# A change to a kernel

A Trainium2 kernel in raw Bass. Each change is traced through the code before it is run; then its result is given, and at the end why.

## The inputs

From the reference program:

~~~python
D_MODEL = 1024
BATCH = 1
SEQ = 512
DEPTH = 2
GRID_W = 64
CTX_LEN = 256
NA_HEADS = 6
NA_DIM = 64
NA_WIN_ROWS = 8
NA_WIN_COLS = 16
MLA_HEADS = 4
MLA_Q_RANK = 256
MLA_KV_RANK = 128
MLA_NOPE = 128
MLA_ROPE = 64
MLA_V = 128
MLA_BLOCK = 128
SWA_HEADS = 6
SWA_KV_HEADS = 2
SWA_DIM = 64
SWA_WINDOW = 128
SWA_BLOCK = 128
N_EXPERTS = 16
EXPERT_FF = 1024
CAPACITY_FACTOR = 2
N_BRANCH = 3
ROPE_BASE = 10000.0
EPS = 1e-6
NA_W = NA_HEADS * NA_DIM
MLA_QK = MLA_NOPE + MLA_ROPE
MLA_W = MLA_HEADS * MLA_V
SWA_W = SWA_HEADS * SWA_DIM
SWA_KV_W = SWA_KV_HEADS * SWA_DIM
IN_SPLITS = (NA_W, NA_W, NA_W, MLA_Q_RANK, MLA_KV_RANK, MLA_ROPE, SWA_W, SWA_KV_W, SWA_KV_W, N_BRANCH * D_MODEL)
D_IN = sum(IN_SPLITS)
kernel_name = 'hybrid_na_mla_swa_ecmoe_dit'
_drawn_inputs = setup_inputs
def setup_inputs(seed: int = 0) -> dict:
    key = jax.random.key(seed)
    ks = jax.random.split(key, 32)
    L, D = DEPTH, D_MODEL
    def nrm(k, shape, scale):
        return jax.random.normal(k, shape, jnp.float32) * scale
    def gain(k, shape):
        return 1.0 + 0.1 * jax.random.normal(k, shape, jnp.float32)
    return {
        'x': nrm(ks[0], (BATCH, SEQ, D), 1.0),
        'c': nrm(ks[1], (BATCH, D), 1.0),
        'ctx': nrm(ks[2], (BATCH, CTX_LEN, D), 1.0),
        'c_ctx': nrm(ks[3], (D,), 1.0),
        'norm1_g': gain(ks[4], (L, D)),
        'norm2_g': gain(ks[5], (L, D)),
        'w_ada': nrm(ks[6], (L, D, 6 * D), 0.5 * D ** -0.5),
        'b_ada': nrm(ks[7], (L, 6 * D), 0.01),
        'w_in': nrm(ks[8], (L, D, D_IN), D ** -0.5),
        'na_q_g': gain(ks[9], (L, NA_DIM)),
        'na_k_g': gain(ks[10], (L, NA_DIM)),
        'na_rpb': nrm(ks[11], (L, NA_HEADS, 2 * NA_WIN_ROWS - 1, 2 * NA_WIN_COLS - 1), 0.5),
        'mla_q_norm': gain(ks[12], (L, MLA_Q_RANK)),
        'mla_w_uq': nrm(ks[13], (L, MLA_Q_RANK, MLA_HEADS * MLA_QK), MLA_Q_RANK ** -0.5),
        'mla_kv_norm': gain(ks[14], (L, MLA_KV_RANK)),
        'mla_w_ukv': nrm(ks[15], (L, MLA_KV_RANK, MLA_HEADS * (MLA_NOPE + MLA_V)), MLA_KV_RANK ** -0.5),
        'mla_q_g': gain(ks[16], (L, MLA_QK)),
        'mla_k_g': gain(ks[17], (L, MLA_QK)),
        'swa_q_g': gain(ks[18], (L, SWA_DIM)),
        'swa_k_g': gain(ks[19], (L, SWA_DIM)),
        'swa_sink': nrm(ks[20], (L, SWA_HEADS), 0.5),
        'w_na_o': nrm(ks[21], (L, NA_W, D), NA_W ** -0.5),
        'w_mla_o': nrm(ks[22], (L, MLA_W, D), MLA_W ** -0.5),
        'w_swa_o': nrm(ks[23], (L, SWA_W, D), SWA_W ** -0.5),
        'w_o': nrm(ks[24], (L, D, D), D ** -0.5),
        'router': nrm(ks[25], (L, D, N_EXPERTS), D ** -0.5),
        'w_gate': nrm(ks[26], (L, N_EXPERTS, D, EXPERT_FF), D ** -0.5),
        'w_up': nrm(ks[27], (L, N_EXPERTS, D, EXPERT_FF), D ** -0.5),
        'w_down': nrm(ks[28], (L, N_EXPERTS, EXPERT_FF, D), EXPERT_FF ** -0.5),
    }
def setup_inputs(seed=0):
    import zlib
    import numpy as np
    out = dict(_drawn_inputs(seed))
    spreads = {}
    factors = {'norm1_g': 6.546,
     'b_ada': 6.248,
     'na_q_g': 8.0,
     'na_k_g': 8.0,
     'na_rpb': 6.832,
     'mla_q_norm': 8.0,
     'mla_kv_norm': 8.0,
     'mla_q_g': 8.0,
     'mla_k_g': 8.0,
     'swa_q_g': 8.0,
     'swa_k_g': 8.0,
     'swa_sink': 8.0}
    for name, (base, spread) in spreads.items():
        noise = np.random.default_rng([zlib.crc32(name.encode()), seed]).standard_normal(out[name].shape)
        drawn = base * np.exp(spread * noise) if base else spread * noise
        out[name] = __import__('jax').numpy.asarray(drawn.astype(out[name].dtype))
    for name, factor in factors.items():
        out[name] = (out[name] * factor).astype(out[name].dtype)
    return out
~~~

## The kernel

This version passes the check below. Parts that the changes do not touch are left out, as marked.

~~~python
from contextlib import ExitStack
import numpy as np
import concourse.bass as bass
from concourse import mybir
F32, F32R = mybir.dt.float32, mybir.dt.float32r
ALU = mybir.AluOpType
ACT = mybir.ActivationFunctionType
AX = mybir.AxisListType
ds = bass.ds
P = 128
GRID_W = 64
NA_HEADS, NA_DIM, NA_WIN_COLS = 6, 64, 16
MLA_HEADS, MLA_Q_RANK, MLA_KV_RANK, MLA_NOPE, MLA_ROPE, MLA_V = 4, 256, 128, 128, 64, 128
MLA_QK = MLA_NOPE + MLA_ROPE
SWA_HEADS, SWA_KV_HEADS, SWA_DIM, SWA_WINDOW = 6, 2, 64, 128
N_EXPERTS, EXPERT_FF, CAPACITY_FACTOR = 16, 1024, 2
# ... lines 17 to 28 left out
GROUPS = [(C_NAQ, NA_W, False), (C_NAK, NA_W, True), (C_NAV, NA_W, True),
          (C_CQ, C_SQ - C_CQ, True), (C_SQ, C_SK - C_SQ, False), (C_SK, C_GL - C_SK, True)]
R_NA, R_SW, R_CQ, R_CKV, R_KR, N_STATS = 0, 12, 20, 21, 22, 23
class Chain:
    def __init__(self, eng, sem, base=0):
        self.eng, self.sem, self.base, self.n = eng, sem, base, 0
    def link(self, instruction):
        self.n += 1
        instruction.then_inc(self.sem, 1)
        self.eng.wait_ge(self.sem, self.base + self.n)
def constants(S, L):
    nt, nl = (S + L) // P, S // P
# ... lines 41 to 52 left out
    c0 = np.clip(col - NA_WIN_COLS // 2, 0, GRID_W - NA_WIN_COLS)
# ... lines 54 to 58 left out
    slot_of = np.stack([p % kl + 1, p % kc + 1], 1)
    return {n: np.ascontiguousarray(a, np.float32) for n, a in dict(
        ident=np.eye(P), cos=cos.reshape(P, -1), sin=sin.reshape(P, -1), band=band, colmask=colmask,
        slots=slots, slot_of=slot_of).items()}
def build(nc, x, c, ctx, c_ctx, norm1_g, norm2_g, w_ada, b_ada, w_in, na_q_g, na_k_g, na_rpb,
          mla_q_norm, mla_w_uq, mla_kv_norm, mla_w_ukv, mla_q_g, mla_k_g, swa_q_g, swa_k_g, swa_sink,
          w_na_o, w_mla_o, w_swa_o, w_o, router, w_gate, w_up, w_down, out, dbg=None, stop=None):
    _, S, D = x.shape
    L = ctx.shape[1]
    DEPTH = w_in.shape[0]
    T = S + L
    NT, NL = T // P, S // P
    KD = D // P
    NM = 6 * KD
    KL, KC = CAPACITY_FACTOR * S // N_EXPERTS, CAPACITY_FACTOR * L // N_EXPERTS
    MS = KL + KC
# ... lines 75 to 85 left out
    def sem(stack, name):
        nsem[0] += 1
        stack.sems.append(nc.alloc_semaphore(f"{name}_{nsem[0]}"))
        return stack.sems[-1]
    def sb(stack, name, shape, dtype=F32):
        nsem[0] += 1
        return stack.enter_context(nc.sbuf_tensor(f"{name}_{nsem[0]}", shape, dtype))
# ... lines 93 to 97 left out
    with top:
        xT = sb(top, "xT", [P, KD, T])
        ident = sb(top, "ident", [P, P])
# ... lines 101 to 107 left out
        ps = top.enter_context(nc.psum_tensor("ps", [P, 8, 512], F32))
# ... lines 109 to 225 left out
        def norm(n, hT, ctx_too, ahead=None):
            W = T if ctx_too else S
# ... lines 228 to 273 left out
        def projection(l, hT, proj, last_layer):
            NK, SLOTS = 2, 2
            with Scope() as st:
                h_hi, h_lo = (sb(st, f"h_{q}", [P, KD, T], F32R) for q in ("hi", "lo"))
                wbuf = [sb(st, f"w_in{s}", [P, NK, 448]) for s in range(SLOTS)]
                w_hi, w_lo = ([sb(st, f"w_in_{q}{s}", [P, NK, 448], F32R) for s in range(SLOTS)] for q in ("hi", "lo"))
# ... lines 280 to 283 left out
                multiplied, finished = sem(st, "proj_multiplied"), sem(st, "proj_finished")
# ... lines 285 to 298 left out
                def _(sp):
                    for n in range(N):
# ... lines 301 to 309 left out
                        c0, w, _ = GROUPS[g]
# ... lines 311 to 342 left out
                def keep(eng, copy, parity, g):
                    for j in range(done_by[g], done_by[g + 1]):
                        if j % 2 == parity:
                            c0, w, _ = GROUPS[g]
# ... lines 347 to 349 left out
                def _(dve):
                    for n in range(N):
# ... lines 352 to 359 left out
                        nc.vector.tensor_tensor(w_lo[n % SLOTS][:, :, 0:w], wbuf[n % SLOTS][:, :, 0:w],
                                                w_hi[n % SLOTS][:, :, 0:w].bitcast(F32), ALU.subtract).then_inc(w_lo_made, 1)
                    keep(dve, nc.vector.tensor_copy, 0, len(GROUPS) - 1)
                @block.scalar
                def _(act):
                    for n in range(N):
                        g, w = n // UG, GROUPS[n // UG][1]
                        if g == 0:
                            for k in range(n * NK, (n + 1) * NK):
                                nc.scalar.copy(h_hi[:, k, :], hT[:, k, :]).then_inc(h_hi_made, 1)
# ... lines 370 to 374 left out
                        nc.scalar.copy(w_hi[n % SLOTS][:, :, 0:w], wbuf[n % SLOTS][:, :, 0:w]).then_inc(w_hi_made, 1)
                    keep(act, nc.scalar.copy, 1, len(GROUPS) - 1)
        def statistics(proj, stat, last_layer, ahead):
            full = [(C_NAQ, 64, 12, R_NA), (C_CQ, 256, 1, R_CQ), (C_CKV, 128, 1, R_CKV), (C_KR, 64, 1, R_KR), (C_SQ, 64, 8, R_SW)]
            keys = [(C_NAK, 64, 6, R_NA + 6), (C_CKV, 128, 1, R_CKV), (C_KR, 64, 1, R_KR), (C_SK, 64, 2, R_SW + 6)]
            with Scope() as st:
# ... lines 381 to 398 left out
                def _(dve):
# ... lines 400 to 409 left out
                    for r0, r1, w in ((R_NA, R_CQ, 64), (R_CQ, R_CKV, 256), (R_CKV, R_KR, 128)):
                        nc.vector.tensor_scalar(stat[:, :, r0:r1], stat[:, :, r0:r1], 1.0 / w, EPS,
                                                ALU.mult, ALU.add).then_inc(ch, 1)
# ... lines 413 to 429 left out
        class Attention:
# ... lines 431 to 498 left out
            def dve_units(self, dve, i, chain, maximum, more_sum=None):
# ... lines 500 to 508 left out
                def divide(u):
# ... lines 510 to 519 left out
                    nc.vector.tensor_scalar(self.osb[:, self.tiles.index(t), hh * self.dv:(hh + 1) * self.dv],
                                            ps[:, 6 + u % 2, 0:self.dv], s[:, 1:2], None,
                                            ALU.mult).then_inc(self.divided, 1)
# ... lines 523 to 579 left out
        def neighbourhood(l, proj, stat, oT, bias, colmask, bl, last_layer):
            nq = NL if last_layer else NT
            keys_of = lambda t: list(range(NT)) if t < NL else list(range(NL, NT))
            with Scope() as st:
# ... lines 584 to 627 left out
                def _(dve):
                    dve.wait_ge(gl, 64)
                    nc.vector.tensor_scalar(gain[:, 0:1], gain[:, 0:1], NA_DIM ** -0.5, None, ALU.mult).then_inc(gained, 1)
                    STEPS = 2 * NL + a.U
                    with dve.Fori(0, NA_HEADS // 2) as i:
                        chain = Chain(dve, a.chain, i * STEPS)
                        dve.wait_ge(a.q_turned, 2 * i)
                        for n, (x, nt) in enumerate(((qst, nq), (kst, NT))):
                            nc.vector.tensor_tensor(x[:].rearrange("p t h d -> p t h d"),
                                                    proj[:, 0:nt, ds(n * NA_W + i * P, P)].rearrange("p t (h d) -> p t h d", d=64),
                                                    stat[:, 0:nt, ds(R_NA + 6 * n + 2 * i, 2)].unsqueeze(3).to_broadcast([P, nt, 2, 64]),
                                                    ALU.mult).then_inc(a.staged, 1)
# ... lines 640 to 664 left out
        def windowed(l, proj, stat, oT, last_layer):
            nq = NL if last_layer else NT
            G = SWA_HEADS // SWA_KV_HEADS
            near = lambda t: list(range(max(t - 1, 0), min(t + 2, NL)))
            keys_of = lambda t: (near(t) if t < NL else []) + list(range(NL, NT))
            with Scope() as st:
# ... lines 671 to 747 left out
                def _(act):
                    act.wait_ge(a.q_turned, 1)
                    nc.scalar.copy(kT[:, 0:S], ps[:, 4, 0:S])
                    nc.scalar.copy(kT[:, S:T], ps[:, 5, 0:L]).then_inc(a.qk_kept, 1)
# ... lines 752 to 760 left out
        def latent(l, proj, stat, oT, last_layer):
# ... lines 762 to 764 left out
            with Scope() as st:
# ... lines 766 to 850 left out
                def _(dve):
# ... lines 852 to 864 left out
                    for q in range(QC + 1):
                        dve.wait_ge(rt, q + 1)
                        b = 2 * (q % 2)
                        if q == QC or nq > NL:
                            nc.vector.tensor_scalar(cT_[:, q, S:T], ps[:, b + 1, 0:L], gain[:, 2 + q:3 + q], None, ALU.mult).then_inc(rk[1], 1)
# ... lines 870 to 872 left out
                    with dve.Fori(0, MLA_HEADS) as i:
# ... lines 874 to 887 left out
                        nc.vector.tensor_scalar(r2[:], r2[:], 1.0 / MLA_QK, EPS, ALU.mult, ALU.add).then_inc(root, 1)
# ... lines 889 to 893 left out
                        nc.vector.tensor_tensor(qst, qst, r2[:, 0, 0:nq].unsqueeze(2).to_broadcast([P, nq, MLA_QK]), ALU.mult).then_inc(a.staged, 1)
# ... lines 895 to 910 left out
                def _(act):
                    for q in range(QC + 1):
# ... lines 913 to 915 left out
                        nc.scalar.mul(cT_[:, q, 0:S], ps[:, 2 * (q % 2), 0:S], gain[:, 2 + q:3 + q]).then_inc(rk[0], 1)
# ... lines 917 to 933 left out
        def merge(l, hT, oT, mT, ctx_too):
            W = T if ctx_too else S
            rows = ((w_na_o, 0, 3), (w_mla_o, 6, 4), (w_swa_o, 3, 3))
            RAW, SPLIT = 3, 2
            with Scope() as st:
                h_hi, h_lo = (sb(st, f"hm_{q}", [P, KD, W], F32R) for q in ("hi", "lo"))
                wg = [sb(st, f"w_gates{s}", [P, KD, P]) for s in range(RAW)]
                w_hi, w_lo = ([sb(st, f"w_gates_{q}{s}", [P, KD, P], F32R) for s in range(SPLIT)] for q in ("hi", "lo"))
# ... lines 942 to 947 left out
                logits, ys, sigs, gated, ch = (sem(st, q) for q in ("logits", "branch_out", "gates", "gated", "merge_chain"))
# ... lines 949 to 953 left out
                def _(sp):
                    def load(i, u):
                        dc, b = units[u]
                        n = i * UN + u
                        c0 = i * 2 * P + dc * P
                        if b == 0:
                            if not isinstance(i, int):
                                sp.wait_ge(ys, n - 3)
                            for w, q0, nq in rows[:2]:
                                sp.dma_start(wy[dc][:, q0:q0 + nq], w[l].rearrange("(k p) n -> p k n", p=P)[:, :, ds(c0, P)]).then_inc(yl[dc], 16)
                            for g in range(2):
                                sp.dma_start(wy[dc][g * 64:(g + 1) * 64, 3:6],
                                             w_swa_o[l].rearrange("(g j d) n -> g d j n", g=2, d=64)[g][:, :, ds(c0, P)]).then_inc(yl[dc], 16)
                        if not isinstance(i, int) or u >= RAW:
                            sp.wait_ge(w_lo_made, n - RAW + 1)
                        sp.dma_start(wg[u % RAW][:], w_in[l].rearrange("(k p) n -> p k n", p=P)[:, :, ds(C_GL + b * D + c0, P)]).then_inc(gl[u % RAW], 16)
# ... lines 970 to 1001 left out
                def _(act):
                    for k in range(KD):
                        nc.scalar.copy(h_hi[:, k, :], hT[:, k, 0:W]).then_inc(h_hi_made, 1)
                    with act.Fori(0, NI) as i:
                        for u in range(UN):
# ... lines 1007 to 1009 left out
                            nc.scalar.copy(w_hi[u % SPLIT][:], wg[u % RAW][:]).then_inc(w_hi_made, 1)
# ... lines 1011 to 1016 left out
                def _(dve):
                    for k in range(KD):
                        dve.wait_ge(h_hi_made, k + 1)
                        nc.vector.tensor_tensor(h_lo[:, k, :], hT[:, k, 0:W], h_hi[:, k, :].bitcast(F32), ALU.subtract).then_inc(h_lo_made, 1)
                    STEPS = 4
                    with dve.Fori(0, NI) as i:
                        chain = Chain(dve, ch, i * STEPS)
                        def split(u):
                            dve.wait_ge(w_hi_made, i * UN + u + 1)
                            nc.vector.tensor_tensor(w_lo[u % SPLIT][:], wg[u % RAW][:], w_hi[u % SPLIT][:].bitcast(F32), ALU.subtract).then_inc(w_lo_made, 1)
                        def gate(u):
# ... lines 1028 to 1046 left out
        def output_projection(l, mT, ctx_too):
            W = T if ctx_too else S
            RAW, SPLIT = 3, 2
            with Scope() as st:
                m_hi, m_lo = (sb(st, f"m_{q}", [P, KD, W], F32R) for q in ("hi", "lo"))
                w = [sb(st, f"w_o{s}", [P, KD, P]) for s in range(RAW)]
                w_hi, w_lo = ([sb(st, f"w_o_{q}{s}", [P, KD, P], F32R) for s in range(SPLIT)] for q in ("hi", "lo"))
                wl = [sem(st, f"w_o_loaded{s}") for s in range(RAW)]
                m_hi_made, m_lo_made, w_hi_made, w_lo_made = (sem(st, "w_o_" + q) for q in ("m_hi", "m_lo", "w_hi", "w_lo"))
                multiplied, added = sem(st, "w_o_multiplied"), sem(st, "w_o_added")
# ... lines 1057 to 1064 left out
                def _(pe):
                    for d in range(KD):
                        if d >= 2:
                            pe.wait_ge(added, d - 1)
# ... lines 1069 to 1078 left out
                        mm.then_inc(multiplied, 1)
                @block.scalar
                def _(act):
                    def round_(d):
                        act.wait_ge(wl[d % RAW], 16 * (d // RAW + 1))
                        if d >= SPLIT:
                            act.wait_ge(multiplied, d - SPLIT + 1)
                        nc.scalar.copy(w_hi[d % SPLIT][:], w[d % RAW][:]).then_inc(w_hi_made, 1)
                    for k in range(KD):
                        nc.scalar.copy(m_hi[:, k, :], mT[:, k, 0:W]).then_inc(m_hi_made, 1)
# ... lines 1089 to 1093 left out
                def _(dve):
                    def add(d):
                        dve.wait_ge(multiplied, d + 1)
# ... lines 1097 to 1099 left out
                        last.then_inc(added, 1)
                    def split(d):
                        dve.wait_ge(w_hi_made, d + 1)
                        nc.vector.tensor_tensor(w_lo[d % SPLIT][:], w[d % RAW][:], w_hi[d % SPLIT][:].bitcast(F32), ALU.subtract).then_inc(w_lo_made, 1)
                    for k in range(KD):
                        dve.wait_ge(m_hi_made, k + 1)
                        nc.vector.tensor_tensor(m_lo[:, k, :], mT[:, k, 0:W], m_hi[:, k, :].bitcast(F32), ALU.subtract).then_inc(m_lo_made, 1)
                        if k in (3, 4):
                            split(k - 3)
                    for d in range(SPLIT, KD):
                        split(d)
# ... lines 1111 to 1122 stand in the diff
                zero = sb(st, "zero", [E, S])
                wl, lg, ch, ex, at, hk, ht, kept, pt, zs = (sem(st, q) for q in (
                    "router_loaded", "logits", "route_chain", "aff_exp", "aff_turned", "tokens_kept", "tokens_turned", "aff_kept", "pos_turned", "zeroed"))
                block = st.enter_context(nc.Block())
                @block.sync
# ... lines 1128 to 1131 left out
                def _(pool):
                    nc.gpsimd.memset(zero[:], 0.0).then_inc(zs, 1)
                    nc.gpsimd.memset(posm[:], 0.0).then_inc(zs, 1)
                @block.tensor
                def _(pe):
# ... lines 1137 to 1142 left out
                    def tokens(g):
                        if g >= 4:
                            pe.wait_ge(hk, g - 3)
                        t, half = g // 2, g % 2
                        for q in range(4):
                            k = 4 * half + q
                            mm = nc.tensor.transpose(ps[:, 2 + g % 4, q * P:(q + 1) * P], h2T[:, k, t * P:(t + 1) * P], ident[:])
# ... lines 1150 to 1152 left out
                    pe.wait_ge(ex, 2)
                    for t in range(nt):
                        mm = nc.tensor.transpose(ps[0:E, 6 + t // NL, (t % NL) * P:(t % NL + 1) * P], aff[:, t, :], ident[:])
                    mm.then_inc(at, 1)
                    for g in range(4, 2 * nt):
# ... lines 1158 to 1164 stand in the diff
                    act.wait_ge(ch, 2)
                    nc.scalar.activation(aff[:], aff[:], ACT.Exp).then_inc(ex, 1)
                    for g in range(2 * nt):
                        act.wait_ge(ht, g + 1)
                        nc.scalar.copy(h2[:, g // 2, (g % 2) * 512:(g % 2 + 1) * 512], ps[:, 2 + g % 4, :]).then_inc(hk, 1)
                @block.vector
                def _(dve):
                    chain = Chain(dve, ch)
                    dve.wait_ge(lg, 1)
                    raw = ps[:, 0, 0:nt * E].rearrange("p (t e) -> p t e", e=E)
                    chain.link(nc.vector.tensor_reduce(small[:, 0], raw, AX.X, ALU.max))
                    nc.vector.tensor_tensor(aff[:], raw, small[:, 0].unsqueeze(2).to_broadcast([P, nt, E]), ALU.subtract).then_inc(ch, 1)
# ... lines 1177 to 1180 left out
                    nc.vector.tensor_tensor(aff[:], aff[:], small[:, 1].unsqueeze(2).to_broadcast([P, nt, E]), ALU.mult).then_inc(ex, 1)
                    dve.wait_ge(at, 1)
                    for z, t0, m in streams(ctx_too):
                        last = nc.vector.tensor_copy(affT[:, t0:t0 + m], ps[0:E, 6 + z, 0:m])
                    chain.link(last)
                    dve.wait_ge(zs, 2)
                    for z, t0, m in streams(ctx_too):
                        cur, rest = affT[:, t0:t0 + m], left[:, t0:t0 + m]
                        chain.link(nc.vector.max(top8[:], cur))
                        chain.link(nc.vector.match_replace(rest, top8[:], cur, -1.0))
                        rounds = (KL, KC)[z] // 8 - 1
                        for _ in range(rounds):
# ... lines 1193 to 1201 stand in the diff
                    nc.vector.tensor_copy(posm[:, 0:nt, 0:E], ps[:, 0, 0:nt * E].rearrange("p (t e) -> p t e", e=E))
        class Ring:
            UNITS, SLOTS = 24, 6
            ORDER = [(s, j, kh) for s in range(2) for j in range(4) for kh in range(2)] + \
                    [(s, j, kh) for s in range(2) for j in range(4, 6) for kh in range(2)]
            def __init__(self, st):
                self.slot = [sb(st, f"w_expert{j}", [P, KD // 2, 512]) for j in range(self.SLOTS)]
                self.loaded = [sem(st, f"w_expert_loaded{j}") for j in range(self.SLOTS)]
            def load(self, sp, l, chunk, q):
                s, j, kh = self.ORDER[q % self.UNITS]
                w = (w_gate, w_up, w_gate, w_up, w_down, w_down)[j]
                half = (0, 0, 1, 1, 0, 1)[j]
# ... lines 1214 to 1220 stand in the diff
            zs_ = streams(ctx_too)
            KZ = (KL, KC)
# ... lines 1223 to 1256 stand in the diff
                    sp.dma_start(slot_of[:], const["slot_of"]).then_inc(consts, 16)
                    def load(i, q):
                        sp.wait_ge(w_lo_made, Q * i + q - ring.SLOTS + 1)
                        ring.load(sp, l, [2 * KD * i + c * KD // 2 for c in range(4)], q)
                    for q in range(ring.SLOTS, Q):
                        load(0, q)
                    with sp.Fori(1, NP) as i:
                        for q in range(Q):
                            load(i, q)
                @block.gpsimd
                def _(pool):
                    def prepare(i, end):
                        pool.wait_ge(spread, i)
                        for z, _, _ in zs_:
                            k, c0 = KZ[z], 2 * KL * z
# ... lines 1272 to 1276 left out
                def _(pe):
                    def gather(i, banks):
                        pe.wait_ge(one_hot, i + 1)
                        for b in banks:
                            if b >= 2:
                                pe.wait_ge(xg_hi_made, 4 * i + b - 1)
                                pe.wait_ge(xg_lo_made, 4 * i + b - 1)
                            for d in range(2):
                                chunk = ps[:, 4 + b % 2, d * 2 * M:(d + 1) * 2 * M].rearrange("p (e c) -> p e c", e=2)
                                for z, t0, m in zs_:
                                    for t in range(m // P):
# ... lines 1288 to 1293 stand in the diff
                        pe.wait_ge(hidden, 4 * i + 2 * s + 2)
                        for k in range(KD):
                            mm = nc.tensor.transpose(ps[:, 4 + k // 4, (k % 4) * M:(k % 4 + 1) * M], act_[s][:, k * P:(k + 1) * P], ident[0:M, 0:M])
                        mm.then_inc(turned, 1)
                    def unit(i, q):
                        s, j, kh = ring.ORDER[q]
                        n = Q * i + q
                        if q == 0:
                            pe.wait_ge(xg_hi_made, 4 * i + 4)
                            pe.wait_ge(xg_lo_made, 4 * i + 4)
                            pe.wait_ge(added, i * NS)
                        if s == 1 and j in (0, 2) and kh == 0:
                            pe.wait_ge(hidden, 4 * i + 1 + j // 2)
                        if j == 4 and kh == 0:
# ... lines 1308 to 1314 stand in the diff
                        pe.wait_ge(w_hi_made, n + 1)
                        for k in range(4):
                            nc.tensor.matmul(ps[0:M, b, :], x_hi[k], w_hi[q % AHEAD][:, k, :], start=(kh == 0 and k == 0), stop=False)
                            nc.tensor.matmul(ps[0:M, b, :], x_lo[k], w_hi[q % AHEAD][:, k, :], start=False, stop=False)
                        pe.wait_ge(w_lo_made, n + 1)
                        for k in range(4):
                            mm = nc.tensor.matmul(ps[0:M, b, :], x_hi[k], w_lo[q % AHEAD][:, k, :], start=False, stop=(kh == 1 and k == 3))
                        mm.then_inc(multiplied, 1)
                    def pair(i, end):
                        for q in range(Q):
                            unit(i, q)
                            if q == 13:
                                turn(i, 0)
                            if q == 17:
                                turn(i, 1)
                                pe.wait_ge(picked, i + 1)
# ... lines 1331 to 1338 stand in the diff
                                    pe.wait_ge(aT_hi_made, 4 * i + 4)
# ... lines 1340 to 1353 stand in the diff
                @block.vector
                def _(dve):
                    def split(i, q):
                        dve.wait_ge(w_hi_made, Q * i + q + 1)
                        nc.vector.tensor_tensor(w_lo[q % AHEAD][:], ring.slot[q % ring.SLOTS][:], w_hi[q % AHEAD][:].bitcast(F32),
                                                ALU.subtract).then_inc(w_lo_made, 1)
                    def one_hots(i):
                        for z, t0, m in zs_:
                            k = KZ[z]
                            for t in range(m // P):
                                last = nc.vector.tensor_tensor(oh[z][:, t], posm[:, t0 // P + t, ds(2 * i, 2)].unsqueeze(2).to_broadcast([P, 2, k]),
                                                               slots[:, 0:k].unsqueeze(1).to_broadcast([P, 2, k]), ALU.is_equal)
                        last.then_inc(one_hot, 1)
# ... lines 1367 to 1376 stand in the diff
                                dve.wait_ge(silued, 4 * i + 2 * s + h + 1)
# ... lines 1378 to 1387 stand in the diff
                            if q in (16, 20):
                                s = (q - 16) // 4
                                for b in range(2):
                                    dve.wait_ge(aT_hi_made, 4 * i + 2 * s + b + 1)
                                    c = slice(4 * b, 4 * b + 4)
                                    nc.vector.tensor_tensor(aT_lo[s][:, c].rearrange("p k m -> p (k m)"), ps[:, 4 + b, 0:4 * M],
                                                            aT_hi[s][:, c].rearrange("p k m -> p (k m)").bitcast(F32),
                                                            ALU.subtract).then_inc(aT_lo_made, 1)
                            if q == 12 and end > Q:
# ... lines 1397 to 1412 stand in the diff
                            add(i, n)
                    def add(i, n):
                        z, t0, m, d = order[n]
                        dve.wait_ge(scattered, i * NS + n + 1)
                        nc.vector.scalar_tensor_tensor(xT[:, d, t0:t0 + m], ps[:, n % 4, 0:m], modT[:, 5 * KD + d, z:z + 1],
                                                       xT[:, d, t0:t0 + m], ALU.mult, ALU.add).then_inc(added, 1)
# ... lines 1419 to 1422 left out
                    rest(0, range(4))
                    pairs(dve, pair)
                @block.scalar
                def _(act):
                    def round_(i, q):
                        act.wait_ge(ring.loaded[q % ring.SLOTS], 16 * (Q // ring.SLOTS * i + q // ring.SLOTS + 1))
                        if q >= AHEAD:
                            act.wait_ge(multiplied, Q * i + q - AHEAD + 1)
                        nc.scalar.copy(w_hi[q % AHEAD][:], ring.slot[q % ring.SLOTS][:]).then_inc(w_hi_made, 1)
                    def gathered_hi(i, banks):
# ... lines 1433 to 1462 stand in the diff
                    pairs(act, pair)
        def store():
            with Scope() as st:
                rows = sb(st, "out_rows", [P, NL, D])
# ... lines 1467 to 1477 left out
                def keep(eng, copy, parity):
                    for t in range(NL):
                        eng.wait_ge(turned, 2 * t + parity + 1)
                        copy(rows[:, t, parity * 512:(parity + 1) * 512], ps[:, (2 * t + parity) % 4, :]).then_inc(kept[parity], 1)
# ... lines 1482 to 1495 left out
        for l in range(DEPTH):
            last = l == DEPTH - 1
            modulation(l)
            with Scope() as mixed:
                mT = None
                with Scope() as mixers:
# ... lines 1502 to 1516 left out
                    mT = sb(mixers, "mT", [P, KD, T])
                    merge(l, hT, oT, mT, not last)
                    output_projection(l, mT, not last)
            with Scope() as moe:
                nt = NL if last else NT
# ... lines 1522 to 1533 stand in the diff
        "w_na_o", "w_mla_o", "w_swa_o", "w_o", "router", "w_gate", "w_up", "w_down"]
def kernel(**inputs):
    import numpy as _np
    import concourse.bacc as _bacc
# ... lines 1538 to 1548 left out
~~~

## The check

Each version is built for the chip and then run in the instruction-level simulator with its race detector on. The run must end, and the outputs must be finite and agree with the reference within bounds. A version can fail by a data race, a semaphore race, a deadlock, NaN or inf, wrong values, a read of memory that it has not written, or a refusal by the build. The simulator fills memory that was never written with NaN and refuses most reads of bytes that still belong to an earlier tile.

## Change 1, to the kernel above

~~~diff
--- before.py
+++ after.py
@@ -1111,12 +1111,13 @@
                         add(d - SPLIT)
                     for d in range(KD - SPLIT, KD):
                         add(d)
-        def route(l, h2T, h2, posm, posT, affT, ctx_too):
+        def route(l, h2T, h2, aff, posm, posT, ctx_too):
             nt = NT if ctx_too else NL
             E = N_EXPERTS
             with Scope() as st:
                 wr = sb(st, "router", [P, KD, E])
-                aff = sb(st, "affinity", [P, nt, E])
+                affT = sb(st, "affinity_by_expert", [E, T])
+                count = sb(st, "slot_count", [E, T])
                 small = sb(st, "route_small", [P, 2, nt])
                 left = sb(st, "left", [E, T])
                 top8 = sb(st, "top8", [E, 8])
@@ -1158,7 +1159,7 @@
                         tokens(g)
                     pe.wait_ge(pt, 1)
                     for t in range(nt):
-                        mm = nc.tensor.transpose(ps[:, 0, t * E:(t + 1) * E], posT[:, t * P:(t + 1) * P], ident[0:E, 0:E])
+                        mm = nc.tensor.transpose(ps[:, 0, t * E:(t + 1) * E], posT[:, t * P:(t + 1) * P].bitcast(F32), ident[0:E, 0:E])
                     mm.then_inc(at, 1)
                 @block.scalar
                 def _(act):
@@ -1193,9 +1194,8 @@
                             chain.link(nc.vector.max(top8[:], rest))
                             chain.link(nc.vector.match_replace(rest, top8[:], rest, -1.0))
                         chain.link(nc.vector.tensor_tensor(rest, rest, cur, ALU.not_equal))
-                        p_ = posT[:, t0:t0 + m]
-                        chain.link(nc.vector.tensor_tensor_scan(p_, rest, zero[:, 0:m], 0.0, ALU.add, ALU.add))
-                        last = nc.vector.tensor_tensor(p_, p_, rest, ALU.mult)
+                        chain.link(nc.vector.tensor_tensor_scan(count[:, t0:t0 + m], rest, zero[:, 0:m], 0.0, ALU.add, ALU.add))
+                        last = nc.vector.tensor_tensor(posT[:, t0:t0 + m], count[:, t0:t0 + m], rest, ALU.mult)
                         chain.link(last)
                     nc.vector.tensor_copy(small[:, 0, 0:1], small[:, 1, 0:1]).then_inc(pt, 1)
                     dve.wait_ge(at, 2)
@@ -1214,7 +1214,7 @@
                 src = w[l].rearrange("e (k p) n -> p (e k) n", p=P)
                 sp.dma_start(self.slot[q % self.SLOTS][:], src[:, ds(chunk[2 * s + kh], KD // 2), half * 512:(half + 1) * 512])\
                     .then_inc(self.loaded[q % self.SLOTS], 16)
-        def experts(l, ring, h2, posm, posT, affT, ctx_too):
+        def experts(l, ring, h2, aff, posm, posT, ctx_too):
             E = N_EXPERTS
             M = MS if ctx_too else KL
             W = T if ctx_too else S
@@ -1223,34 +1223,30 @@
             Q, AHEAD = ring.UNITS, 3
             with Scope() as st:
                 slots, slot_of = sb(st, "slots", [P, KL]), sb(st, "slot_of", [P, 2])
-                sel = sb(st, "pick_pair", [E, 2 * MS])
+                sel = sb(st, "pick_pair", [E, 2 * MS], F32R)
                 w_hi, w_lo = ([sb(st, f"w_{q}{s}", [P, KD // 2, 512], F32R) for s in range(AHEAD)] for q in ("hi", "lo"))
                 oh = [sb(st, f"one_hot{z}", [P, (S, L)[z] // P, 2, KZ[z]]) for z, _, _ in zs_]
                 xg_hi, xg_lo = (sb(st, f"gathered_{q}", [P, KD, 2, M], F32R) for q in ("hi", "lo"))
                 act_ = [sb(st, f"hidden{s}", [M, FF]) for s in range(2)]
                 aT_hi, aT_lo = ([sb(st, f"hidden_T_{q}{s}", [P, FF // P, M], F32R) for s in range(2)] for q in ("hi", "lo"))
-                Y = [sb(st, f"expert_out{z}", [2 * KZ[z], D]) for z, _, _ in zs_]
-                affb = sb(st, "affinity_rows", [P, W])
-                G = sb(st, "scatter", [P, W])
+                y_hi, y_lo = ([sb(st, f"expert_out_{q}{z}", [2 * KZ[z], D], F32R) for z, _, _ in zs_] for q in ("hi", "lo"))
+                gate, gate_next = sb(st, "gate", [P, 2]), sb(st, "gate_next", [P, 2])
+                G = sb(st, "scatter", [P, W], F32R)
                 consts, picked, one_hot, gathered = (sem(st, "moe_" + q) for q in ("consts_loaded", "picked", "one_hot", "gathered"))
                 xg_hi_made, xg_lo_made, w_hi_made, w_lo_made = (sem(st, "moe_" + q) for q in ("xg_hi", "xg_lo", "w_hi", "w_lo"))
                 multiplied, silued, hidden, turned = (sem(st, "moe_" + q) for q in ("multiplied", "silued", "hidden", "turned"))
-                aT_hi_made, aT_lo_made, y_act, y_dve = (sem(st, "moe_" + q) for q in ("aT_hi", "aT_lo", "y_act", "y_dve"))
-                spread, aff_copied, scatter, scattered, added = (sem(st, "moe_" + q) for q in ("spread", "aff_copied", "scatter", "scattered", "added"))
+                aT_hi_made, aT_lo_made, y_hi_made, y_lo_made = (sem(st, "moe_" + q) for q in ("aT_hi", "aT_lo", "y_hi", "y_lo"))
+                gates = sem(st, "moe_gates")
+                spread, scatter, scattered, added = (sem(st, "moe_" + q) for q in ("spread", "scatter", "scattered", "added"))
                 block = st.enter_context(nc.Block())
                 NP = E // 2
+                GATES = 4 * M
                 order = [(z, t0, m, d) for d in range(KD) for z, t0, m in zs_]
                 NS = len(order)
                 def pairs(eng, body):
                     with eng.Fori(0, NP - 1) as i:
                         body(i, Q + AHEAD)
                     body(NP - 1, Q)
-                def keep_down(eng, copy, i, s, h, signal):
-                    eng.wait_ge(multiplied, Q * i + 16 + 4 * s + 2 * h + 2)
-                    for z, _, _ in zs_:
-                        k, r0 = KZ[z], KL * z
-                        last = copy(Y[z][s * k:(s + 1) * k, h * 512:(h + 1) * 512], ps[r0:r0 + k, 6 + h, :])
-                    last.then_inc(signal, 1)
                 @block.sync
                 def _(sp):
                     sp.dma_start(slots[:], const["slots"]).then_inc(consts, 16)
@@ -1288,6 +1284,11 @@
                                         mm = nc.tensor.matmul(chunk[:, :, KL * z:KL * z + KZ[z]],
                                                               h2[:, t0 // P + t, (2 * b + d) * P:(2 * b + d + 1) * P], oh[z][:, t],
                                                               start=(t == 0), stop=(t == m // P - 1))
+                            if b == 3:
+                                for z, t0, m in zs_:
+                                    for t in range(m // P):
+                                        mm = nc.tensor.matmul(ps[0:2 * KZ[z], 5, GATES + 2 * z:GATES + 2 * z + 2], oh[z][:, t].rearrange("p e s -> p (e s)"),
+                                                              aff[:, t0 // P + t, ds(2 * i, 2)], start=(t == 0), stop=(t == m // P - 1))
                             mm.then_inc(gathered, 1)
                     def turn(i, s):
                         pe.wait_ge(consts, 32)
@@ -1308,7 +1309,7 @@
                             pe.wait_ge(aT_hi_made, 4 * i + 2 * s + 2)
                             pe.wait_ge(aT_lo_made, 4 * i + 2 * s + 2)
                         if s == 1 and j >= 4 and kh == 0:
-                            pe.wait_ge((y_act, y_dve)[j - 4], 2 * i + 1)
+                            pe.wait_ge(y_lo_made, 4 * i + j - 3)
                         b = j if j < 4 else j + 2
                         src = (xg_hi, xg_lo) if j < 4 else (aT_hi[s], aT_lo[s])
                         x_hi, x_lo = [[x[:, k, s, :] if j < 4 else x[:, k, :] for k in range(4 * kh, 4 * kh + 4)] for x in src]
@@ -1331,8 +1332,7 @@
                                 for z, t0, m in zs_:
                                     w = 2 * KZ[z]
                                     c0 = 2 * KL * z
-                                    nc.tensor.matmul(ps[0:w, 2 * z, 0:m], sel[:, c0:c0 + w], posT[:, t0:t0 + m], start=True, stop=True)
-                                    mm = nc.tensor.matmul(ps[0:w, 2 * z + 1, 0:m], sel[:, c0:c0 + w], affT[:, t0:t0 + m], start=True, stop=True)
+                                    mm = nc.tensor.matmul(ps[0:w, 2 * z, 0:m], sel[:, c0:c0 + w], posT[:, t0:t0 + m], start=True, stop=True)
                                 mm.then_inc(spread, 1)
                             if q in (19, 21) and end > Q:
                                 if q == 19:
@@ -1340,14 +1340,15 @@
                                     pe.wait_ge(aT_lo_made, 4 * i + 4)
                                 gather(i + 1, (0, 1) if q == 19 else (2, 3))
                         pe.wait_ge(scatter, i + 1)
-                        pe.wait_ge(y_act, 2 * i + 2)
                         for n, (z, t0, m, d) in enumerate(order):
-                            if n == NS // 2:
-                                pe.wait_ge(y_dve, 2 * i + 2)
+                            if n in (0, NS // 2):
+                                half = 2 * n // NS
+                                pe.wait_ge(y_lo_made, 4 * i + 3 + half)
                             if n >= 4:
                                 pe.wait_ge(added, i * NS + n - 3)
-                            nc.tensor.matmul(ps[:, n % 4, 0:m], Y[z][:, d * P:(d + 1) * P], G[0:2 * KZ[z], t0:t0 + m],
-                                             start=True, stop=True).then_inc(scattered, 1)
+                            g = G[0:2 * KZ[z], t0:t0 + m]
+                            nc.tensor.matmul(ps[:, n % 4, 0:m], y_hi[z][:, d * P:(d + 1) * P], g, start=True, stop=False)
+                            nc.tensor.matmul(ps[:, n % 4, 0:m], y_lo[z][:, d * P:(d + 1) * P], g, start=False, stop=True).then_inc(scattered, 1)
                     pe.wait_ge(consts, 32)
                     gather(0, range(4))
                     pairs(pe, pair)
@@ -1367,10 +1368,28 @@
                     def rest(i, banks):
                         for b in banks:
                             dve.wait_ge(xg_hi_made, 4 * i + b + 1)
+                            if b == 3:
+                                for z, _, _ in zs_:
+                                    for e in range(2):
+                                        r_ = slice(e * KZ[z], (e + 1) * KZ[z])
+                                        c = GATES + 2 * z + e
+                                        nc.vector.tensor_copy(gate_next[r_, z:z + 1], ps[r_, 5, c:c + 1])
                             x = xg_hi[:, 2 * b:2 * b + 2].rearrange("p k e m -> p (k e m)")
                             nc.vector.tensor_tensor(xg_lo[:, 2 * b:2 * b + 2].rearrange("p k e m -> p (k e m)"),
                                                     ps[:, 4 + b % 2, 0:4 * M], x.bitcast(F32), ALU.subtract).then_inc(xg_lo_made, 1)
+                    def down_lo(i, s, h):
+                        dve.wait_ge(gates, i + 1)
+                        dve.wait_ge(y_hi_made, 4 * i + 2 * s + h + 1)
+                        for z, _, _ in zs_:
+                            k, r0 = KZ[z], KL * z
+                            r_, c = slice(s * k, (s + 1) * k), slice(h * 512, (h + 1) * 512)
+                            last = nc.vector.scalar_tensor_tensor(y_lo[z][r_, c], ps[r0:r0 + k, 6 + h, :], gate[r_, z:z + 1],
+                                                                  y_hi[z][r_, c].bitcast(F32), ALU.mult, ALU.subtract)
+                        last.then_inc(y_lo_made, 1)
                     def pair(i, end):
+                        dve.wait_ge(xg_lo_made, 4 * i + 4)
+                        dve.wait_ge(y_lo_made, 4 * i)
+                        nc.vector.tensor_copy(gate[:], gate_next[:]).then_inc(gates, 1)
                         for q in range(AHEAD, end):
                             if q in (6, 10, 14, 18):
                                 s, h = (q - 6) // 8, (q - 6) // 4 % 2
@@ -1378,10 +1397,10 @@
                                 dve.wait_ge(multiplied, Q * i + q - 2)
                                 a_ = act_[s][:, h * 512:(h + 1) * 512]
                                 nc.vector.tensor_tensor(a_, a_, ps[0:M, 2 * h + 1, :], ALU.mult).then_inc(hidden, 1)
-                            if q == 22:
-                                keep_down(dve, nc.vector.tensor_copy, i, 0, 1, y_dve)
+                            if q in (21, 23, 25):
+                                down_lo(i, (q - 21) // 4, (q - 21) // 2 % 2)
                             if q == 26:
-                                keep_down(dve, nc.vector.tensor_copy, i, 1, 1, y_dve)
+                                down_lo(i, 1, 1)
                                 for n in range(4):
                                     add(i, n)
                             split(i, q)
@@ -1397,16 +1416,16 @@
                                 dve.wait_ge(gathered, 4 * i + 4)
                                 one_hots(i + 1)
                             if q == 21:
-                                dve.wait_ge(aff_copied, i + 1)
+                                dve.wait_ge(spread, i + 1)
                                 for z, t0, m in zs_:
                                     w = 2 * KZ[z]
-                                    last = nc.vector.scalar_tensor_tensor(G[0:w, t0:t0 + m], ps[0:w, 2 * z, 0:m], slot_of[0:w, z:z + 1],
-                                                                          affb[0:w, t0:t0 + m], ALU.is_equal, ALU.mult)
+                                    last = nc.vector.tensor_scalar(G[0:w, t0:t0 + m], ps[0:w, 2 * z, 0:m], slot_of[0:w, z:z + 1], None, ALU.is_equal)
                                 last.then_inc(scatter, 1)
                             if q in (22, 24) and end > Q:
                                 rest(i + 1, (0, 1) if q == 22 else (2, 3))
                         if end == Q:
-                            keep_down(dve, nc.vector.tensor_copy, i, 1, 1, y_dve)
+                            down_lo(i, 1, 0)
+                            down_lo(i, 1, 1)
                             for n in range(4):
                                 add(i, n)
                         for n in range(4, NS):
@@ -1433,30 +1452,33 @@
                         for b in banks:
                             act.wait_ge(gathered, 4 * i + b + 1)
                             nc.scalar.copy(xg_hi[:, 2 * b:2 * b + 2].rearrange("p k e m -> p (k e m)"), ps[:, 4 + b % 2, 0:4 * M]).then_inc(xg_hi_made, 1)
+                    def down_hi(i, s, h):
+                        act.wait_ge(multiplied, Q * i + 16 + 4 * s + 2 * h + 2)
+                        act.wait_ge(gates, i + 1)
+                        for z, _, _ in zs_:
+                            k, r0 = KZ[z], KL * z
+                            r_ = slice(s * k, (s + 1) * k)
+                            last = nc.scalar.mul(y_hi[z][r_, h * 512:(h + 1) * 512], ps[r0:r0 + k, 6 + h, :], gate[r_, z:z + 1])
+                        last.then_inc(y_hi_made, 1)
                     def pair(i, end):
                         for q in range(AHEAD, end):
                             if q in (4, 8, 12, 16):
                                 s, h = (q - 4) // 8, (q - 4) // 4 % 2
                                 act.wait_ge(multiplied, Q * i + q - 2)
                                 nc.scalar.activation(act_[s][:, h * 512:(h + 1) * 512], ps[0:M, 2 * h, :], ACT.Silu).then_inc(silued, 1)
-                            if q in (20, 24):
-                                keep_down(act, nc.scalar.copy, i, (q - 20) // 4, 0, y_act)
+                            if q in (20, 22, 24, 26):
+                                down_hi(i, (q - 20) // 4, (q - 20) // 2 % 2)
                             round_(i, q)
                             if q in (16, 20):
                                 s = (q - 16) // 4
                                 act.wait_ge(turned, 2 * i + s + 1)
                                 for b in range(2):
                                     nc.scalar.copy(aT_hi[s][:, 4 * b:4 * b + 4].rearrange("p k m -> p (k m)"), ps[:, 4 + b, 0:4 * M]).then_inc(aT_hi_made, 1)
-                            if q == 20:
-                                act.wait_ge(spread, i + 1)
-                                for z, t0, m in zs_:
-                                    w = 2 * KZ[z]
-                                    last = nc.scalar.copy(affb[0:w, t0:t0 + m], ps[0:w, 2 * z + 1, 0:m])
-                                last.then_inc(aff_copied, 1)
                             if q in (22, 24) and end > Q:
                                 gathered_hi(i + 1, (0, 1) if q == 22 else (2, 3))
                         if end == Q:
-                            keep_down(act, nc.scalar.copy, i, 1, 0, y_act)
+                            down_hi(i, 1, 0)
+                            down_hi(i, 1, 1)
                     for q in range(AHEAD):
                         round_(0, q)
                     gathered_hi(0, range(4))
@@ -1522,12 +1544,13 @@
                 ring = Ring(moe)
                 h2 = sb(moe, "h2", [P, nt, D])
                 posm = sb(moe, "slot_by_token", [P, nt, N_EXPERTS])
-                posT, affT = sb(moe, "slot_by_expert", [N_EXPERTS, T]), sb(moe, "affinity_by_expert", [N_EXPERTS, T])
+                posT = sb(moe, "slot_by_expert", [N_EXPERTS, T], F32R)
+                aff = sb(moe, "affinity", [P, nt, N_EXPERTS])
                 with Scope() as normed:
                     h2T = sb(normed, "h2T", [P, KD, T])
                     norm(1, h2T, not last, lambda sp: [ring.load(sp, l, (0, KD // 2), q) for q in range(ring.SLOTS)])
-                    route(l, h2T, h2, posm, posT, affT, not last)
-                experts(l, ring, h2, posm, posT, affT, not last)
+                    route(l, h2T, h2, aff, posm, posT, not last)
+                experts(l, ring, h2, aff, posm, posT, not last)
         store()
 _INS = ["x", "c", "ctx", "c_ctx", "norm1_g", "norm2_g", "w_ada", "b_ada", "w_in", "na_q_g", "na_k_g", "na_rpb",
         "mla_q_norm", "mla_w_uq", "mla_kv_norm", "mla_w_ukv", "mla_q_g", "mla_k_g", "swa_q_g", "swa_k_g", "swa_sink",
~~~

### Trace

1. Hunks in order.
 - `route`: `aff` becomes an argument; `affT` and a new `count` [16, 768] are local; `posT` is read through `bitcast(F32)`; the scan writes `count` and the product writes `posT`.
 - `experts` allocations: `sel`, `G` become F32R; `Y`, `affb` go; `y_hi`, `y_lo`, `gate`, `gate_next` [P, 2] come; semaphores `y_act`, `y_dve`, `aff_copied` give way to `y_hi_made`, `y_lo_made`, `gates`.
 - PE: gate matmuls into bank 5 from column `GATES`; the wait before banks 6 and 7 are reused; spread of `posT` only; scatter by `y_hi` and `y_lo`.
 - DVE: `gate_next` copies, `down_lo`, the `gate` copy, `G` as a comparison.
 - ACT: `down_hi`; the `affb` copy goes.
 - Allocation at the bottom: `posT` F32R, `aff` in `moe`.

2. Route. Does the new `count` link stay ordered? The scan is a `chain.link`, so the product that reads `count` waits for it. `posT` holds selected slot numbers up to 64 or zero, small integers. The transposes read it as F32 beside F32 `ident`. `aff` is finished by the multiplication that increments `ex`, and the transposes wait `ex` 2. `experts` reads it from another block after `route`. The added wait on the chain does not disturb the numbered `act.wait_ge(ch, 2)`, which comes earlier.

3. Space. Known bytes per partition in `experts` for layer 0: `xT` 24576, `ident` 512, ring 49152, `h2` 24576, `posm` 384, `posT` 3072, `aff` 384, `slots` and `slot_of` 264, `sel` 768, `w_hi/lo` 49152, `oh` 2560, `xg` 12288, `act_` 8192, `aT` 12288, the four y buffers 16384, gates 16, `G` 3072. The sum is 207640. The usable space is about 208 KiB, leaving about 5,200 before `modT` (384 if it holds 48 by 2 words) and other top buffers. The top allocations at 101 to 107 are left out, so the total cannot be closed. The change itself adds 8192 − 3072 − 3072 + 384 + 16 = 2448. No overflow is shown.

4. Gate matmuls. M = 96 gives `GATES` = 384; gather chunks use columns 0 to 383 of bank 5 and gates use 384 to 387. In the last layer M = 64 and columns 256, 257 are used. Does `start=True` spoil the b = 3 sums? The Trainium skill's PSUM page says the flag clears bits, not data, and both chunk groups are already stopped. The z = 0 gates finish before the z = 1 gates start, so no open group is broken. `oh[z][:, t]` is 128 or 64 columns wide and the output partitions match. `one_hots(i + 1)` waits `gathered` 4i + 4, whose increment is now on the last gate matmul.

5. Reading bank 5. `rest` waits `xg_hi_made` for b = 3 before the `gate_next` copies, so ACT has left that bank. PE returns to bank 5 in `turn`, after unit 0 waited `xg_lo_made` 4i + 4. That increment follows the gate copies on the FIFO Vector queue, so no collision appears.

6. Which bytes of `gate_next` are written? The only writer is `nc.vector.tensor_copy(gate_next[r_, z:z + 1], ps[r_, 5, c:c + 1])`.
 - z = 0, KZ = 64: e = 0 writes rows 0 to 63 and e = 1 writes 64 to 127 of column 0. Column 0 is complete.
 - z = 1, KZ = 32: e = 0 writes rows 0 to 31 and e = 1 writes 32 to 63 of column 1. Rows 64 to 127 of column 1 have no writer.
 - Last layer, `zs_` with one stream: column 1 has no writer at all.
 
 The reader is `nc.vector.tensor_copy(gate[:], gate_next[:])`, which takes all 128 rows and both columns. Could a left-out line initialise the buffer? `gate_next` is a new name; every line that uses it is an added line of the diff, and the unchanged left-out lines cannot name it. No memset covers it. So at the start of pair 0 of layer 0, on every schedule, the Vector engine reads 64 four-byte words that no instruction of this block wrote. They are either never written (NaN fill) or leftovers of an earlier tile at that address.

7. Does it matter downstream? `down_hi` and `down_lo` use `gate[r_, z:z + 1]` with `r_` in 0 to 63 for z = 1, so the bad words never enter arithmetic that reaches an output. The values stay right; the read itself is what the check forbids.

8. Ordering of `gate`. Pair i waits `xg_lo_made` 4i + 4 and `y_lo_made` 4i, so the gate copies have completed and all previous `down_hi` readers, awaited through `y_hi_made`, are done. At i = 0 the values are 4 and 0, both met after `rest(0, range(4))`. `down_lo` waits `gates` i + 1 before `rest(i + 1)` overwrites `gate_next` at q = 24.

9. Deadlock check over one pair.
 - ACT q = 20 waits 18 units; DVE q = 21 then forms `y_lo_made` 4i + 1; PE unit 20 waits for it.
 - ACT q = 22 waits 20 units; DVE q = 23 gives 4i + 2; PE unit 22 waits that.
 - ACT q = 24 waits 22 units, DVE q = 25 gives 4i + 3; ACT q = 26 waits 24 units, DVE q = 26 gives 4i + 4.
 - PE scatter waits 4i + 3, and 4i + 4 at n = NS/2. In a pair with end = 27 these are all reached.
 - The last pair stops at q = 23 and issues both (1, 0) and (1, 1) afterwards, on both engines.
 
 Each wait has an earlier producer; no cycle forms.

10. Operands and arithmetic. `y_hi + y_lo` reproduces gate times output, and `G` becomes a one-hot, equal to the former product. `y_hi`, `y_lo`, `G`, `sel`, `posT` pair F32R with F32R. In `down_lo` the two SBUF operands `gate[r_]` and `y_hi[z][r_]` start on the same partition; only the PSUM input starts elsewhere. `sel`'s writer at 1272 to 1276 is left out. `G` is written after `spread`, and PE reuses banks 0 and 2 only after `scatter`.

11. Weighing. Ordering, counts, banks and values close. Space is tight but unproved. The certain fault is step 6: the full copy of `gate_next` reads rows 64 to 127 of column 1 unwritten in the first pair. It is met on every schedule before any output. The forecast is a refused read of unwritten or stale bytes; the remaining chance of passing lies in the values being unused.

Verdict before the run: it reads memory that it has not written, or goes out of bounds (chance of passing: 13 in 100).

### Result

The version read memory that it had not written, or went out of bounds.

~~~text
RuntimeError: Attempt to read data for sbuf tensor gate_next_313 (id: 180) accessed memory that's potentially conflicting with
  - w_in_lo1_54 (line 92, 
~~~

## Trying a fix

Step 6 found this fault: the full copy of `gate_next` is the refused read. In the message, `gate_next_313` (id 180) is that buffer, and `w_in_lo1_54` is an earlier tile of `projection` whose bytes lie under it. Line 92 is the allocation in `sb`; the message is cut there.

~~~diff
--- before.py
+++ after.py
@@ -1390,5 +1390,8 @@
                         dve.wait_ge(xg_lo_made, 4 * i + 4)
                         dve.wait_ge(y_lo_made, 4 * i)
-                        nc.vector.tensor_copy(gate[:], gate_next[:]).then_inc(gates, 1)
+                        for z, _, _ in zs_:
+                            w = 2 * KZ[z]
+                            last = nc.vector.tensor_copy(gate[0:w, z:z + 1], gate_next[0:w, z:z + 1])
+                        last.then_inc(gates, 1)
                         for q in range(AHEAD, end):
                             if q in (6, 10, 14, 18):
~~~

The copies now take rows 0 to 127 of column 0 and, with two streams, rows 0 to 63 of column 1, exactly the bytes that `rest` writes and the down steps read. `gates` still rises once per pair, on the last copy of the in-order Vector queue. No space is added. The remaining risk is a later fault in the new gate matmuls, the `y_lo` waits or the rounding, which the stopped run may have hidden. Chance of passing: 84 in 100.

The patched version passed the check.

The run confirms that, with the copy limited to the written rows, the patched version ends without a refused read or a race and with values within bounds; it was not run on a chip. The patch cures the fault: the stale words are no longer read. It gives up no part of the change and adds no wait, since `gates` still rises once per pair. No other place to mend shows.

## Why change 1 failed

The rule that decides the case is in the check's text: most reads of bytes that still belong to an earlier tile are refused, and this copy's is, whatever becomes of the value. Before the change the like buffer, `affb`, was written and read through the same slice, `[0:w, t0:t0 + m]`, so no unwritten row was touched. That the first pair of the first layer raised it is likely, as the message prints no pair.

A chip would likely not be harmed. `down_hi` and `down_lo` use only `gate[r_, z:z + 1]`, with `r_` inside 0 to 63 for z = 1, so the stale words reach no result; by the code only the checker objects. The failing version was not run on a chip.

The trace in hindsight. The forecast was right. Step 6 decided it by setting the rows written against the rows that `gate[:], gate_next[:]` reads; its count of 64 words holds, and the message settles its open alternative: leftovers of an earlier tile.

Step 2 is false in "The added wait on the chain": the scan was already inside `chain.link` before the change, so the number of links is the same and no wait was added.

The run reached the read, so the space total that step 3 left open for the unprinted top allocations did fit. Step 10 left the unprinted writer of `sel` open; the patched version passes with it.

To carry over. When a change adds a buffer filled slice by slice, compare the rows and columns that the writers have covered, for every stream and every layer, with those that each read takes, even if the unwritten part reaches no result.
